# A change to a kernel

A Trainium2 kernel in raw Bass. Each change is traced through the code before it is run; then its result is given, and at the end why.

## The inputs

From the reference program:

~~~python
D_MODEL = 1024
BATCH = 1
SEQ = 2048
DEPTH = 1
MIX_WIDTH = D_MODEL
ATT_WIDTH = MIX_WIDTH // 2
CONV_WIDTH = MIX_WIDTH - ATT_WIDTH
ATT_HEADS = 4
ATT_DH = ATT_WIDTH // (2 * ATT_HEADS)
ATT_VH = 2 * ATT_DH
CONV_GROUPS = 8
CONV_K = 3
D_FF = ((8 * D_MODEL // 3 + 255) // 256) * 256
N_BUCKETS = 32
MAX_DISTANCE = 128
Q_BLOCK = 128
EPS = 1e-6
IN_WIDTH = 3 * ATT_WIDTH + 3 * CONV_WIDTH
kernel_name = 'hybrid_diffattn_shortconv_encoder'
_drawn_inputs = setup_inputs
def setup_inputs(seed: int = 0) -> dict:
    key = jax.random.key(seed)
    ks = jax.random.split(key, 20)
    f32 = jnp.float32
    nrm = lambda k, shape, scale: jax.random.normal(k, shape, f32) * scale
    return {
        'x': jax.random.normal(ks[0], (BATCH, SEQ, D_MODEL), f32),
        'norm_mix_g': 1.0 + nrm(ks[1], (DEPTH, D_MODEL), 0.02),
        'w_in': nrm(ks[2], (DEPTH, D_MODEL, IN_WIDTH), D_MODEL ** -0.5),
        'lambda_q1': nrm(ks[3], (DEPTH, ATT_DH), 0.1),
        'lambda_k1': nrm(ks[4], (DEPTH, ATT_DH), 0.1),
        'lambda_q2': nrm(ks[5], (DEPTH, ATT_DH), 0.1),
        'lambda_k2': nrm(ks[6], (DEPTH, ATT_DH), 0.1),
        'subln_g': 1.0 + nrm(ks[7], (DEPTH, ATT_VH), 0.02),
        'rel_bias': nrm(ks[8], (N_BUCKETS, ATT_HEADS), 0.5),
        'conv_w': nrm(ks[9], (DEPTH, CONV_K, CONV_WIDTH), CONV_K ** -0.5),
        'w_out': nrm(ks[10], (DEPTH, MIX_WIDTH, D_MODEL), MIX_WIDTH ** -0.5),
        'norm_ffn_g': 1.0 + nrm(ks[11], (DEPTH, D_MODEL), 0.02),
        'w_gate': nrm(ks[12], (DEPTH, D_MODEL, D_FF), D_MODEL ** -0.5),
        'w_up': nrm(ks[13], (DEPTH, D_MODEL, D_FF), D_MODEL ** -0.5),
        'w_down': nrm(ks[14], (DEPTH, D_FF, D_MODEL), D_FF ** -0.5),
        'final_g': 1.0 + nrm(ks[15], (D_MODEL,), 0.02),
    }
def setup_inputs(seed=0):
    import zlib
    import numpy as np
    out = dict(_drawn_inputs(seed))
    spreads = {}
    factors = {'lambda_q1': 4.691,
     'lambda_k1': 3.414,
     'lambda_q2': 8.0,
     'subln_g': 5.848,
     'norm_ffn_g': 4.87,
     'final_g': 2.859}
    for name, (base, spread) in spreads.items():
        noise = np.random.default_rng([zlib.crc32(name.encode()), seed]).standard_normal(out[name].shape)
        drawn = base * np.exp(spread * noise) if base else spread * noise
        out[name] = __import__('jax').numpy.asarray(drawn.astype(out[name].dtype))
    for name, factor in factors.items():
        out[name] = (out[name] * factor).astype(out[name].dtype)
    return out
~~~

## The kernel

This version passes the check below. Parts that the changes do not touch are left out, as marked.

~~~python
from contextlib import ExitStack
import concourse.bass as bass
from concourse import mybir
from concourse.alu_op_type import AluOpType as ALU
FP32 = mybir.dt.float32
F32R = mybir.dt.float32r
ACT = mybir.ActivationFunctionType
AXIS = mybir.AxisListType
P = 128
BANK = 512
SEQ, D = 2048, 1024
HEADS, DH = 4, 64
D_FF = 2816
EPS = 1e-6
LAM_INIT = 0.2
# ... lines 16 to 21 stand in the diff
F_CHUNKS = D_FF // P
TILES = SEQ // 2 // P
HALF = SEQ // 2
NEAR = 3 * P
LOWEST = -3.0e38
REACH = 256
def build(nc, x, norm_mix_g, w_in, lambda_q1, lambda_k1, lambda_q2, lambda_k2, subln_g, rel_bias, conv_w,
# ... lines 29 to 34 stand in the diff
    w_in_v = w_in[0].rearrange("(kt p) n -> p kt n", p=P)
    x_rows = x[0]
    with ExitStack() as kept:
        def sem(name):
            return kept.enter_context(nc.semaphore(name))
        def keep(name, shape, dt=FP32):
            return kept.enter_context(nc.sbuf_tensor(name, shape, dt))
        identity = keep("identity", [P, P])
        neg_half = keep("neg_half", [P, 4])
        bias_edges = keep("bias_edges", [P, HEADS, 2])
        neg_lambda = keep("neg_lambda", [P, 1])
# ... lines 46 to 71 stand in the diff
        rel_loaded, gain_loaded, const_loaded = map(sem, ("rel_loaded", "gain_loaded", "const_loaded"))
        identity_ready, rel_ready, bias_mm, bias_out, bias_stored = map(
            sem, ("identity_ready", "rel_ready", "bias_mm", "bias_out", "bias_stored"))
        lam_summed, lam_exped, lam_step = map(sem, ("lam_summed", "lam_exped", "lam_step"))
        w_loaded = [sem(f"w_loaded_{i}") for i in range(3)]
        x_loaded = [sem(f"x_loaded_{i}") for i in range(2)]
        w_hi_ready = sem("w_hi_ready")
        w_lo_ready = sem("w_lo_ready")
        sumsq_ready, mean_ready, rstd_ready = map(sem, ("sumsq_ready", "mean_ready", "rstd_ready"))
        u_ready = sem("u_ready")
        turned = sem("turned")
# ... lines 83 to 132 stand in the diff
        neg_max_ready, exp_ready, recip_ready, ratio_ready, scaled, mixed_ready = map(
            sem, ("neg_max_ready", "exp_ready", "recip_ready", "ratio_ready", "scaled", "mixed_ready"))
# ... lines 135 to 138 left out
        def exists(h, t, ahead=0):
            return not isinstance(h, int) or 0 <= 16 * h + t + ahead < 16 * HEADS
# ... lines 141 to 151 left out
        def turned_bank(h, t, index):
            return tile_turned[:, (groups_before(0, 16 * h + t if isinstance(h, int) else t) + index) % 2]
        def window_slice(t, half):
# ... lines 155 to 172 stand in the diff
        def back_buf(name, shape, dt=FP32, stack=back):
            return stack.enter_context(nc.sbuf_tensor(name, shape, dt))
        z_lo = ExitStack()
        z_t_lo = back_buf("z_t_lo", [P, KT, HALF], F32R, z_lo)
# ... lines 177 to 179 left out
        rows = back_buf("rows", [P, TILES, D])
# ... lines 181 to 224 left out
        block = kept.enter_context(nc.Block())
        @block.sync
        def _(sp):
            def load_weights(triple, r, column):
                sp.wait_ge(w_lo_ready, 3 * triple + r + 1)
                sp.dma_start(w_raw[:, r], w_in_v[:, :, bass.ds(column, P)]).then_inc(w_loaded[r], 16)
            def load_x(sb, j):
                sp.wait_ge(u_ready, 4 * sb + j + 1)
                rows = x_rows[sb * BANK + j * P:sb * BANK + (j + 1) * P, :] if isinstance(sb, int) else x_rows[bass.ds(sb * BANK + j * P, P), :]
# ... lines 234 to 244 left out
            for i, vec in enumerate((lambda_q1, lambda_k1, lambda_q2, lambda_k2)):
                sp.dma_start(lam_in[:, i], vec[0:1, :].to_broadcast([P, DH])).then_inc(const_loaded, 16)
            with nc.allow_non_contiguous_dma(reason="a few hundred elements, once"):
                sp.dma_start(subln_col[:, :], subln_g.rearrange("a p -> p a")).then_inc(const_loaded, 16)
                for g in range(CONV_GROUPS):
# ... lines 250 to 257 stand in the diff
                if not first:
                    store_first(sb - 1, 2)
# ... lines 260 to 264 left out
            store_first(SB - 2, 2)
            for r in range(3):
                load_weights(1, r, 3 * P + P * r)
# ... lines 268 to 284 stand in the diff
                    sp.dma_start(conv_dram[bass.ds(P * g, P), sb * BANK:(sb + 1) * BANK],
                                 conv_y[:, sb * BANK:(sb + 1) * BANK]).then_inc(conv_stored, 16)
            with sp.Fori(0, CONV_GROUPS - 1) as g:
                for r in range(3):
                    load_weights(g + QKV_TRIPLES + 1, r, P * g + CONV_FIRST[r] + P)
# ... lines 290 to 326 stand in the diff
                    load_v(head, tt)
                if t in (8, 9) and exists(h, 16):
                    sp.wait_ge(group_turned, groups_before(h, t - 2))
                    load_v(h + 1, t - 8)
                if t == 10 and exists(h, 16):
                    sp.wait_ge(window_ready, 3 * h + 2)
                    load_near(h + 1)
                if t % 4 == 3 and exists(h, t, -11):
                    sp.wait_ge(att_ready, 4 * h + t // 4 - 2 + 1)
# ... lines 336 to 345 stand in the diff
                for t in LATER:
                    attention_step(h, t)
            for t in LATER:
                attention_step(HEADS - 1, t)
            sp.wait_ge(att_stored, 16 + 16 * 16)
            def load_rows(half, i):
                sp.wait_ge(out_stored[i], 16 * half + 16)
                sp.dma_start(rows[:, i], x_rows[bass.ds(half * HALF + i * P, P), :]).then_inc(rows_loaded[i], 16)
# ... lines 354 to 394 left out
        def _(pool):
# ... lines 396 to 398 left out
            nc.gpsimd.affine_select(out=identity[:, :], in_=identity[:, :], compare_op=ALU.not_equal, fill=1.0,
                                    base=0, pattern=[[-1, P]], channel_multiplier=1).then_inc(identity_ready, 1)
# ... lines 401 to 424 left out
            with pool.Fori(0, 2) as half:
                for n in range(2):
                    for i in range(TILES):
                        pool.wait_ge(row_mean_ready, 2 * TILES * half + TILES * n + i + 1)
# ... lines 429 to 443 stand in the diff
                if isinstance(sb, int):
                    at = slice(sb * BANK + j * P, sb * BANK + (j + 1) * P)
                else:
                    nc.scalar.activation(carrier[:, j % 2:j % 2 + 1], identity[:, 0:1], ACT.Copy)
                    at = bass.ds(sb * BANK + j * P, P)
                nc.scalar.activation(u_t[0][:, :, at], u_turned[:, j % 2], ACT.Copy).then_inc(u_hi_ready, 1)
# ... lines 450 to 457 stand in the diff
                bias_vec = stage[:, h * BANK:(h + 1) * BANK]
                act.wait_ge(bias_mm, h + 1)
                nc.scalar.activation(bias_vec, projected[:, h * BANK:(h + 1) * BANK], ACT.Copy).then_inc(bias_out, 1)
                nc.scalar.activation(bias_edges[:, h], projected[:, h * BANK:(h + 1) * BANK:2 * REACH - 1],
                                     ACT.Copy).then_inc(bias_out, 1)
                act.wait_ge(bias_out, 2 * h + 1)
                act.dma_start(bias_dram[h], bias_vec).then_inc(bias_stored, 16)
# ... lines 465 to 487 left out
            with act.Fori(1, SB - 1) as sb:
                turn_next_block(sb, False)
            evacuate_first(SB - 2, 2)
# ... lines 491 to 505 stand in the diff
                    act.wait_ge(piece_ready, 12 * g + 12 * QKV_TRIPLES + 4 * r + 4)
                    split_weights(g + QKV_TRIPLES + 1, r)
            def fill_near(h):
                act.wait_ge(near_loaded, 16 * h + 16)
                nc.scalar.activation(window[:, HALF:HALF + NEAR], near_stage[:, :], ACT.Copy).then_inc(window_ready, 1)
            def fill_far(h, side):
# ... lines 512 to 528 stand in the diff
                nc.scalar.activation(rows, rows, ACT.Exp, bias=neg_max[:, t % 2, part:part + 1],
                                     accum_out=exp_sum[:, part, t % 16:t % 16 + 1]).then_inc(exp_ready, 1)
            def split_group(h, t, index):
                tile, q = step_groups(h, t)[index]
                act.wait_ge(group_turned, groups_before(h, t) + index + 1)
                if tile is None:
                    dst = v_part[0][:, 4 * q:4 * q + 4]
                else:
                    dst = a_t[0][:, 4 * q:4 * q + 4, tile % 4 * P:(tile % 4 + 1) * P]
                nc.scalar.activation(dst, turned_bank(h, t, index), ACT.Copy).then_inc(group_hi, 1)
            def attention_step(h, t):
# ... lines 540 to 547 left out
                for what in ACT_ORDER[t % 4].split():
# ... lines 549 to 552 left out
                    if what[0] == "g" and int(what[1]) < groups:
                        split_group(h, t, int(what[1]))
                    if what == "o" and exists(h, t, -8):
                        act.wait_ge(o_ready, 4 * h + t // 4 - 1)
                        if not exists(h, t):
# ... lines 558 to 580 stand in the diff
            fill_far(0, 0)
            for t in PROLOGUE:
                attention_step(0, t)
            with act.Fori(0, HEADS - 1) as h:
# ... lines 585 to 632 left out
            with act.Fori(0, 2) as half:
# ... lines 634 to 658 left out
                store_out(half, TILES - 3)
                store_out(half, TILES - 2)
# ... lines 661 to 666 stand in the diff
            dve.sem_inc(conv_evacuated, 4)
            dve.sem_inc(conv_stored, 16)
            dve.wait_ge(rel_loaded, 32)
            nc.vector.tensor_copy(rel_wide[:, :, :], rel_sb[:, :].rearrange("p (h o) -> p h o", o=1)
# ... lines 671 to 678 stand in the diff
                                        ALU.mult, ALU.add).then_inc(mean_ready, 1)
            def scale_x(sb, j):
                dve.wait_ge(rstd_ready, 4 * sb + j + 1)
                if not isinstance(sb, int) or j >= 2:
                    dve.wait_ge(turned, 4 * sb + j + 1)
                nc.vector.scalar_tensor_tensor(u_tile[:, j % 2], x_tile[:, j % 2], rstd[:, j:j + 1],
# ... lines 685 to 708 stand in the diff
            dve.wait_ge(const_loaded, 16 * N_CONST)
            nc.vector.tensor_scalar(subln_col[:, :], subln_col[:, :], 1.0 - LAM_INIT, None, ALU.mult)
            for i in range(2):
                nc.vector.tensor_tensor_reduce(out=lam_in[:, 2 * i], in0=lam_in[:, 2 * i], in1=lam_in[:, 2 * i + 1],
                                               op0=ALU.mult, op1=ALU.add, scale=1.0, scalar=0.0,
                                               accum_out=lam_sum[:, i:i + 1]).then_inc(lam_summed, 1)
            dve.wait_ge(lam_exped, 1)
# ... lines 716 to 727 stand in the diff
                    if r == 2:
                        dve.wait_ge(conv_evacuated, 4 + 12 * g + 8)
                        dve.wait_ge(conv_stored, 16 + 64 * g)
                        nc.vector.tensor_scalar(conv_y[:, :], stage[:, :], taps_of(g, 1), None, ALU.mult).then_inc(conv_step, 1)
                        dve.wait_ge(conv_step, 3 * g + 1)
                        nc.vector.scalar_tensor_tensor(conv_y[:, 1:SEQ], stage[:, 0:SEQ - 1], taps_of(g, 0),
                                                       conv_y[:, 1:SEQ], ALU.mult, ALU.add).then_inc(conv_step, 1)
# ... lines 735 to 738 left out
                    for sb in range(SB):
                        piece = slice(sb * BANK, (sb + 1) * BANK)
# ... lines 741 to 743 left out
                        elif r == 1:
                            dve.wait_ge(conv_evacuated, 4 + 12 * g + sb + 1)
                            nc.vector.tensor_tensor(stage[:, piece], projected[:, piece], stage[:, piece],
                                                    ALU.mult).then_inc(conv_evacuated, 1)
                        else:
                            nc.vector.tensor_tensor(conv_y[:, piece], projected[:, piece], conv_y[:, piece],
                                                    ALU.mult).then_inc(conv_evacuated, 1)
                    if not last:
                        split_weights(g + QKV_TRIPLES + 1, r)
            def taps_of(g, k):
# ... lines 754 to 783 stand in the diff
                                               in1=window[:, window_slice(t, half)], op0=ALU.add, op1=ALU.max,
                                               scale=1.0, scalar=LOWEST, accum_out=row_max[:, part, half:half + 1]).then_inc(bias_added, 1)
            def maximum(h, t, part):
                dve.wait_ge(bias_added, 2 + 64 * h + 4 * t + 2 * part + 2)
                nc.vector.reduce_max(neg_max[:, t % 2, part:part + 1], row_max[:, part], AXIS.X, negate=True).then_inc(neg_max_ready, 1)
            def split_group(h, t, index):
                tile, q = step_groups(h, t)[index]
                if tile is None:
                    at, parts = (slice(None), slice(4 * q, 4 * q + 4)), v_part
                else:
                    at, parts = (slice(None), slice(4 * q, 4 * q + 4), slice(tile % 4 * P, (tile % 4 + 1) * P)), a_t
                dve.wait_ge(group_hi, groups_before(h, t) + index + 1)
                nc.vector.tensor_tensor(parts[1][at], turned_bank(h, t, index), parts[0][at].bitcast(FP32), ALU.subtract).then_inc(group_lo, 1)
            def attention_step(h, t):
# ... lines 798 to 804 left out
                for what in DVE_ORDER[t % 4].split():
# ... lines 806 to 811 left out
                    if what == "r" and exists(h, t, -1):
                        tb, slot = (t - 1) % 16, (t - 1) % 2
# ... lines 814 to 816 left out
                        nc.vector.scalar_tensor_tensor(ratio[:, slot:slot + 1], exp_sum[:, 0, tb:tb + 1], neg_lambda[:, :],
                                                       recip_1[:, slot:slot + 1], ALU.mult, ALU.mult).then_inc(ratio_ready, 1)
                    if what == "h" and exists(h, t, -9):
                        back = (t // 4 - 2) % 4
                        dve.wait_ge(o_mean_ready, 4 * h + t // 4 - 1)
                        nc.vector.scalar_tensor_tensor(head_mean[:, :], sum_0_sq[:, 4 * back:4 * back + 4], EPS, o_norm[:, 0:4],
                                                       ALU.mult, ALU.add).then_inc(head_mean_ready, 1)
                    if what == "a" and exists(h, t, -11):
                        dve.wait_ge(spread_ready, 4 * h + t // 4 - 1)
# ... lines 826 to 843 stand in the diff
            with dve.Fori(0, HEADS - 1) as h:
                for t in LATER:
# ... lines 846 to 848 left out
            dve.sem_inc(m_lo_ready, 4)
            dve.sem_inc(y_added, 2)
# ... lines 851 to 866 left out
            def norm_rows(half, n, i):
                dve.wait_ge(row_rstd_ready, 2 * TILES * half + TILES * n + i + 1)
                gain, dst, done = ((ffn_gain, z_tile[:, i % 2], z_ready), (out_gain, rows[:, i], out_ready))[n]
                nc.vector.scalar_tensor_tensor(dst, rows[:, i], row_rstd[:, i:i + 1], gain[:, :],
                                               ALU.mult, ALU.mult).then_inc(done, 1)
            def split_z(half, i):
                dve.wait_ge(z_hi_ready, TILES * half + i + 1)
                at = slice(i * P, (i + 1) * P)
# ... lines 875 to 944 left out
        def _(pe):
# ... lines 946 to 1008 left out
            def turn_group(h, t, index):
# ... lines 1010 to 1015 left out
                for i in range(4):
                    if tile is None:
                        src = v_stage[:, q % 2, i * P:(i + 1) * P]
                    else:
                        src = exp_0[:, tile % 4, (4 * q + i) * P:(4 * q + i + 1) * P]
# ... lines 1021 to 1027 left out
                if e == 7:
                    last.then_inc(o_ready, 1)
            def units(h, t, ahead, n):
# ... lines 1031 to 1039 stand in the diff
                for what in PE_ORDER[t % 4].split():
                    n = int(what[1:] or 0)
                    if what[0] in "sS":
# ... lines 1043 to 1056 left out
                    if what == "R" and exists(h, t, -10):
                        pe.wait_ge(head_rstd_ready, 4 * h + t // 4 - 1)
                        for j in range(4):
                            last = nc.tensor.matmul(o_norm[:, j * P:(j + 1) * P], head_rstd[:, j:j + 1].to_broadcast([P, P]), identity[:, :],
                                                    start=True, stop=True)
                        last.then_inc(spread_ready, 1)
                for index in range(PE_ORDER[t % 4].count("g"), groups):
                    turn_group(h, t, index)
            pe.wait_ge(w_lo_ready, 3 + 24)
            for what in PE_ORDER[3].split():
                if what[0] == "S":
                    units(0, 0, 0, int(what[1:]))
            for t in PROLOGUE:
                attention_step(0, t)
            with pe.Fori(0, HEADS - 1) as h:
                for t in LATER:
                    attention_step(h, t)
            for t in LATER:
                attention_step(HEADS - 1, t)
            pe.sem_inc(y_ready, 2)
# ... lines 1077 to 1163 left out
~~~

## The check

Each version is built for the chip and then run in the instruction-level simulator with its race detector on. The run must end, and the outputs must be finite and agree with the reference within bounds. A version can fail by a data race, a semaphore race, a deadlock, NaN or inf, wrong values, a read of memory that it has not written, or a refusal by the build. The simulator fills memory that was never written with NaN and refuses most reads of bytes that still belong to an earlier tile. The race detector takes semaphore waits and drains, with what follows from them, as order. Queue order serves between TensorE's matmuls and transposes, except in the row-tile case below; on another engine it does not order a compute instruction's write after an earlier compute instruction's read, whatever the distance. It also counts as data races, when nothing orders them, two engines on one PSUM bank and 32-partition quadrant, reads included; two matmuls from different row tiles of one tiling mode into one bank and quadrant; and two Pool instructions in which different Q7 cores both read or both write the same 16 partitions, the cores being counted from each operand's start partition. A wait on an engine's compute instruction covers its earlier compute instructions. Most reads of SBUF or PSUM bytes last written under another tensor's name are refused, padding included.

## Change 1, to the kernel above

~~~diff
--- before.py
+++ after.py
@@ -16,6 +16,7 @@
 KT = D // P
 SB = SEQ // BANK
 QKV_TRIPLES = 4
+QK_TILES = 8
 CONV_GROUPS = SEQ // 4 // P
 CONV_FIRST = (2048, 2560, 1536)
 KEY_TILES = SEQ // P
@@ -29,6 +30,7 @@
           w_out, norm_ffn_g, w_gate, w_up, w_down, final_g, bucket_onehot, out):
     projected_dram = nc.dram_tensor("projected_t", (16, P, SEQ), FP32, kind="Internal").ap()
     qkv_dram = projected_dram[4:16]
+    qk_lo_dram = nc.dram_tensor("projected_qk_lo_t", (QK_TILES, P, SEQ), FP32, kind="Internal").ap()
     conv_dram = projected_dram[0:4].rearrange("g p s -> (g p) s")
     att_dram = nc.dram_tensor("att_t", (D // 2, SEQ), FP32, kind="Internal").ap()
     bias_dram = nc.dram_tensor("bias_vectors", (HEADS, P, 2 * REACH), FP32, kind="Internal").ap()
@@ -46,26 +48,28 @@
         subln_col = keep("subln_col", [P, 1])
         carrier = keep("carrier", [P, 4])
         front = ExitStack()
-        def buf(name, shape, dt=FP32):
-            return front.enter_context(nc.sbuf_tensor(name, shape, dt))
-        x_tile = buf("x_tile", [P, 2, D])
-        u_tile = buf("u_tile", [P, 2, D])
-        mix_gain = buf("mix_gain", [P, D])
-        u_t = [buf(f"u_t_{n}", [P, KT, SEQ], F32R) for n in ("hi", "lo")]
-        w_raw = buf("w_raw", [P, 3, KT, P])
-        w_part = [buf(f"w_part_{n}", [P, 3, KT, P], F32R) for n in ("hi", "lo")]
-        stage = buf("stage", [P, SEQ])
-        conv_y = buf("conv_y", [P, SEQ])
-        taps = buf("taps", [P, CONV_GROUPS, 3])
-        sumsq = buf("sumsq", [P, 4])
-        mean_eps = buf("mean_eps", [P, 4])
-        rstd = buf("rstd", [P, 4])
-        onehot = buf("onehot", [32, 2 * REACH])
-        rel_sb = buf("rel_sb", [32, HEADS])
-        rel_wide = buf("rel_wide", [32, HEADS, P])
-        lam_in = buf("lam_in", [P, 4, DH])
-        lam_sum = buf("lam_sum", [P, 2])
-        lam_exp = buf("lam_exp", [P, 2])
+        base = (nc.sbuf_base + 63) // 64 * 64
+        def placed(offset, name, shape, dt=FP32):
+            return nc.alloc_sbuf_tensor_at(name, shape, dt, offset=base + offset)
+        x_tile = placed(0, "x_tile", [P, 2, D])
+        u_tile = placed(8192, "u_tile", [P, 2, D])
+        mix_gain = placed(16384, "mix_gain", [P, D])
+        u_t = [placed(20480 + 65536 * n, f"u_t_{'hi' if n == 0 else 'lo'}", [P, KT, SEQ], F32R) for n in range(2)]
+        w_raw = placed(151552, "w_raw", [P, 3, KT, P])
+        w_part = [placed(163840 + 12288 * n, f"w_part_{'hi' if n == 0 else 'lo'}", [P, 3, KT, P], F32R) for n in range(2)]
+        stage = placed(188416, "stage", [P, SEQ])
+        conv_y = placed(196608, "conv_y", [P, SEQ])
+        onehot = placed(204800, "onehot", [32, 2 * REACH])
+        rel_wide = placed(206848, "rel_wide", [32, HEADS, P])
+        lam_in = placed(208896, "lam_in", [P, 4, DH])
+        taps = placed(209920, "taps", [P, CONV_GROUPS, 3])
+        sumsq = placed(209984, "sumsq", [P, 4])
+        mean_eps = placed(210016, "mean_eps", [P, 4])
+        rstd = placed(210048, "rstd", [P, 4])
+        rel_sb = placed(210080, "rel_sb", [32, HEADS])
+        lam_sum = placed(210112, "lam_sum", [P, 2])
+        lam_exp = placed(210144, "lam_exp", [P, 2])
+        first_lo = [stage[:, 3 * BANK:], conv_y[:, 2 * BANK:3 * BANK], conv_y[:, 3 * BANK:]]
         projected = front.enter_context(nc.psum_tensor("projected", [P, 4 * BANK], FP32))
         u_turned = front.enter_context(nc.psum_tensor("u_turned", [P, 2, KT, P], FP32))
         front.close()
@@ -83,50 +87,45 @@
         u_hi_ready = sem("u_hi_ready")
         u_lo_ready = sem("u_lo_ready")
         piece_ready = sem("piece_ready")
+        piece_hi_ready = sem("piece_hi_ready")
         piece_staged = sem("piece_staged")
         stored = [sem(f"stored_{i}") for i in range(4)]
+        lo_stored = [sem(f"lo_stored_{i}") for i in range(4)]
         conv_evacuated = sem("conv_evacuated")
         conv_step = sem("conv_step")
         conv_stored = sem("conv_stored")
         N_CONST = 4 + 1 + CONV_GROUPS
         mid = ExitStack()
-        def mid_buf(name, shape, dt=FP32):
-            return mid.enter_context(nc.sbuf_tensor(name, shape, dt))
-        exp_1 = mid_buf("exp_1", [P, 2, SEQ])
-        q_stage = mid_buf("q_stage", [P, 2, BANK])
-        a_t = [mid_buf(f"a_t_{n}", [P, KEY_TILES, BANK], F32R) for n in ("hi", "lo")]
-        k_sum = mid_buf("k_sum", [P, 2, 2, SEQ], F32R)
-        q_part = [mid_buf(f"q_part_{n}", [P, 2, 2, BANK], F32R) for n in ("hi", "lo")]
-        v_part = [mid_buf(f"v_part_{n}", [P, KEY_TILES, P], F32R) for n in ("hi", "lo")]
-        exp_0 = mid_buf("exp_0", [P, 4, SEQ])
-        window = mid_buf("window", [P, 2 * HALF + NEAR])
-        k_stage = mid_buf("k_stage", [P, 2, BANK])
-        v_stage = mid_buf("v_stage", [P, 2, BANK])
-        near_stage = mid_buf("near_stage", [P, NEAR])
-        o_t = mid_buf("o_t", [P, BANK])
-        o_sq = mid_buf("o_sq", [P, BANK])
-        att_out = mid_buf("att_out", [P, BANK])
-        mean_col = mid_buf("mean_col", [P, 1])
-        row_max = mid_buf("row_max", [P, 2, 2])
-        neg_max = mid_buf("neg_max", [P, 2, 2])
-        exp_sum = mid_buf("exp_sum", [P, 2, 16])
-        sum_0_sq = mid_buf("sum_0_sq", [P, 16])
-        recip_1 = mid_buf("recip_1", [P, 2])
-        ratio = mid_buf("ratio", [P, 2])
-        head_mean = mid_buf("head_mean", [P, 4])
-        head_rstd = mid_buf("head_rstd", [P, 4])
-        wait_pad = mid_buf("wait_pad", [P, 4])
+        k_sum = placed(0, "k_sum", [P, 2, 2, SEQ], F32R)
+        a_t = [placed(32768 + 32768 * n, f"a_t_{'hi' if n == 0 else 'lo'}", [P, KEY_TILES, BANK], F32R) for n in range(2)]
+        exp_0 = placed(98304, "exp_0", [P, 4, SEQ])
+        v_part = [placed(131072 + 8192 * n, f"v_part_{'hi' if n == 0 else 'lo'}", [P, KEY_TILES, P], F32R) for n in range(2)]
+        o_t = placed(147456, "o_t", [P, BANK])
+        o_sq = placed(149504, "o_sq", [P, BANK])
+        q_part = [placed(159744 - 8192 * n, f"q_part_{'hi' if n == 0 else 'lo'}", [P, 2, 2, BANK], F32R) for n in range(2)]
+        window = placed(167936, "window", [P, 2 * HALF + NEAR])
+        exp_1 = placed(177664, "exp_1", [P, 2, SEQ])
+        att_out = placed(194048, "att_out", [P, BANK])
+        v_stage = placed(202240, "v_stage", [P, 2, BANK])
+        near_stage = placed(206336, "near_stage", [P, NEAR])
+        mean_col = placed(210176, "mean_col", [P, 1])
+        row_max = placed(210208, "row_max", [P, 2, 2])
+        neg_max = placed(210240, "neg_max", [P, 2, 2])
+        exp_sum = placed(210272, "exp_sum", [P, 2, 16])
+        sum_0_sq = placed(210400, "sum_0_sq", [P, 16])
+        recip_1 = placed(210464, "recip_1", [P, 2])
+        ratio = placed(210496, "ratio", [P, 2])
+        head_mean = placed(210528, "head_mean", [P, 4])
+        head_rstd = placed(210560, "head_rstd", [P, 4])
+        wait_pad = placed(210592, "wait_pad", [P, 4])
         scores = mid.enter_context(nc.psum_tensor("scores", [P, 2, HALF], FP32))
         tile_turned = mid.enter_context(nc.psum_tensor("tile_turned", [P, 2, 4, P], FP32))
         o_sum = mid.enter_context(nc.psum_tensor("o_sum", [P, BANK], FP32))
         o_norm = mid.enter_context(nc.psum_tensor("o_norm", [P, BANK], FP32))
         mid.close()
-        q_loaded, k_loaded, near_loaded, att_stored = map(sem, ("q_loaded", "k_loaded", "near_loaded", "att_stored"))
-        first_k_loaded = sem("first_k_loaded")
+        k_loaded, near_loaded, att_stored = map(sem, ("k_loaded", "near_loaded", "att_stored"))
+        q_loaded = [sem(f"q_loaded_{i}") for i in range(2)]
         v_loaded = [sem(f"v_loaded_{i}") for i in range(2)]
-        q_hi_ready, k_hi_ready = sem("q_hi_ready"), sem("k_hi_ready")
-        q_ready = sem("q_ready")
-        k_ready = sem("k_ready")
         window_ready = sem("window_ready")
         scores_ready = sem("scores_ready")
         bias_added = sem("bias_added")
@@ -155,18 +154,20 @@
             start = HALF * half + 15 * P - P * (t % 16) - (14 * P - HALF)
             start = min(max(start, 0), HALF + NEAR)
             return slice(start, start + HALF)
+        def weight_scale(triple, r):
+            return DH ** -0.5 if isinstance(triple, int) and 3 * triple + r < HEADS else 1.0
         PROLOGUE, LATER = range(0, 8), range(8, 24)
-        K_LOAD_STEPS, K_SPLIT_STEPS = (8, 9, 11, 12), (9, 11, 12, 14)
+        K_LOAD_STEPS = (8, 9, 11, 12)
         PE_ORDER = ("s1 g0 g1 s2 s3 g2 g3 M",
                     "s0 s1 g0 g1 s2 g2 e0 s3 e1 g3 e2",
                     "s0 e3 g0 s1 g1 e4 s2 s3 e5 g2 R",
                     "s0 e6 g0 s1 g1 s2 g2 e7 s3 g3 g4 S0")
         ACT_ORDER = ("x1 g0 o g1 x0 g2 g3",
-                     "x1 g0 q g1 g2 x0 g3",
+                     "x1 g0 g1 g2 x0 g3",
                      "x1 g0 g1 x0 g2",
                      "x1 g0 g1 g2 x0 g3 g4")
         DVE_ORDER = ("b0 r b1 m0 g0 g1 b2 b3 g2 m1 g3",
-                     "b0 r g0 h b1 g1 m0 b2 g2 b3 q m1 g3",
+                     "b0 r g0 h b1 g1 m0 b2 g2 b3 m1 g3",
                      "b0 r b1 m0 g0 b2 g1 b3 m1 g2",
                      "a b0 r g0 b1 m0 g1 g2 b2 b3 m1 g3 g4")
         back = ExitStack()
@@ -250,8 +251,9 @@
                     sp.dma_start(taps[:, g], conv_w[0, :, g * P:(g + 1) * P].rearrange("k p -> p k")).then_inc(const_loaded, 16)
             def store_first(sb, r):
                 sp.wait_ge(piece_staged, 3 + 3 * sb + r + 1)
-                dst = qkv_dram[r, :, sb * BANK:(sb + 1) * BANK] if isinstance(sb, int) else qkv_dram[r, :, bass.ds(sb * BANK, BANK)]
-                sp.dma_start(dst, stage[:, r * BANK:(r + 1) * BANK]).then_inc(stored[r], 16)
+                rows = slice(sb * BANK, (sb + 1) * BANK) if isinstance(sb, int) else bass.ds(sb * BANK, BANK)
+                sp.dma_start(qkv_dram[r, :, rows], stage[:, r * BANK:(r + 1) * BANK]).then_inc(stored[r], 16)
+                sp.dma_start(qk_lo_dram[r, :, rows], first_lo[r]).then_inc(lo_stored[r], 16)
             def next_block(sb, first):
                 for j in range(4):
                     load_x(sb + 1, j)
@@ -268,17 +270,17 @@
             for r in range(3):
                 store_first(SB - 1, r)
             def store_qkv(t, r):
+                tile = 3 * t + r
                 for sb in range(SB):
+                    piece = slice(sb * BANK, (sb + 1) * BANK)
                     sp.wait_ge(piece_staged, 3 + 12 * t + 4 * r + sb + 1)
-                    sp.dma_start(qkv_dram[bass.ds(3 * t + r, 1), :, sb * BANK:(sb + 1) * BANK],
-                                 stage[:, sb * BANK:(sb + 1) * BANK]).then_inc(stored[sb], 16)
-            with sp.Fori(1, QKV_TRIPLES - 1) as t:
+                    sp.dma_start(qkv_dram[tile, :, piece], stage[:, piece]).then_inc(stored[sb], 16)
+                    if tile < QK_TILES:
+                        sp.dma_start(qk_lo_dram[tile, :, piece], conv_y[:, piece]).then_inc(lo_stored[sb], 16)
+            for t in range(1, QKV_TRIPLES):
                 for r in range(3):
-                    load_weights(t + 1, r, 3 * P * t + 3 * P + P * r)
+                    load_weights(t + 1, r, 3 * P * t + 3 * P + P * r if t + 1 < QKV_TRIPLES else CONV_FIRST[r])
                     store_qkv(t, r)
-            for r in range(3):
-                load_weights(QKV_TRIPLES, r, CONV_FIRST[r])
-                store_qkv(QKV_TRIPLES - 1, r)
             def store_conv(g):
                 for sb in range(SB):
                     sp.wait_ge(conv_evacuated, 4 + 12 * g + 8 + sb + 1)
@@ -290,37 +292,43 @@
                 store_conv(g)
             for sb in range(SB):
                 sp.wait_ge(stored[sb], 16 + 16 * ((4 if sb < 3 else 0) + 9))
-            for half in range(2):
-                sp.dma_start(q_stage[half * DH:(half + 1) * DH], qkv_dram[0, :, 0:BANK].rearrange("(c r) s -> r c s", c=2)
-                             ).then_inc(q_loaded, 16)
-                sp.dma_start(exp_1[half * DH:(half + 1) * DH], qkv_dram[HEADS].rearrange("(c r) s -> r c s", c=2)
-                             ).then_inc(first_k_loaded, 16)
-            store_conv(CONV_GROUPS - 1)
-            sp.wait_ge(conv_stored, 16 + 64 * CONV_GROUPS)
-            sp.wait_ge(bias_stored, 16 * HEADS)
-            sp.wait_ge(piece_ready, 12 * QKV_TRIPLES + 12 * CONV_GROUPS)
-            sp.wait_ge(u_lo_ready, 2 + 4 * SB)
-            def load_q(h, b):
-                sp.wait_ge(q_ready, 4 * h + b + 1)
-                for half in range(2):
-                    src = qkv_dram[bass.ds(h + b // 4, 1), :, (b % 4) * BANK:(b % 4 + 1) * BANK]
-                    sp.dma_start(q_stage[half * DH:(half + 1) * DH], src.rearrange("o (c r) s -> r (o c) s", c=2)).then_inc(q_loaded, 16)
+                sp.wait_ge(lo_stored[sb], 16 + 16 * ((4 if sb < 3 else 0) + 5))
+            def load_q(block):
+                h, b = block
+                for n, src in enumerate((qkv_dram, qk_lo_dram)):
+                    piece = src[bass.ds(h + b // 4, 1), :, (b % 4) * BANK:(b % 4 + 1) * BANK].rearrange("o (c r) s -> r (o c) s", c=2)
+                    for half in range(2):
+                        sp.dma_start(q_part[n][half * DH:(half + 1) * DH, b % 2].bitcast(FP32), piece).then_inc(q_loaded[b % 2], 16)
             def load_k(h, j):
-                sp.wait_ge(k_ready, 4 * h + j + 1)
-                for half in range(2):
-                    src = qkv_dram[bass.ds(h + HEADS, 1), :, j * BANK:(j + 1) * BANK]
-                    sp.dma_start(k_stage[half * DH:(half + 1) * DH], src.rearrange("o (c r) s -> r (o c) s", c=2)).then_inc(k_loaded, 16)
+                for n, src in enumerate((qkv_dram[HEADS:2 * HEADS], qk_lo_dram[HEADS:2 * HEADS])):
+                    piece = src[bass.ds(h, 1), :, j * BANK:(j + 1) * BANK].rearrange("o (c r) s -> r (o c) s", c=2)
+                    slot = k_sum[n * DH:(n + 1) * DH, bass.ds(h % 2, 1), :, j * BANK:(j + 1) * BANK]
+                    sp.dma_start(slot.rearrange("p o c s -> p (o c) s").bitcast(FP32), piece).then_inc(k_loaded, 16)
             def load_v(h, j):
                 sp.dma_start(v_stage[:, j % 2], qkv_dram[bass.ds(h + 2 * HEADS, 1), :, j * BANK:(j + 1) * BANK]).then_inc(v_loaded[j % 2], 16)
             def load_near(h):
                 row = bias_dram[bass.ds(h, 1), 0, 0:1]
                 sp.dma_start(near_stage[:, :], bass.AP(row.tensor, row.offset + P, [[2 * REACH - 1, P], [1, NEAR]])).then_inc(near_loaded, 16)
+            sp.wait_ge(u_lo_ready, 2 + 4 * SB)
+            sp.wait_ge(turned, 2 + 4 * SB)
+            for j in range(4):
+                load_k(0, j)
+            sp.wait_ge(w_lo_ready, 3 + 24)
+            load_q((0, 0))
+            store_conv(CONV_GROUPS - 1)
+            sp.wait_ge(bias_stored, 16 * HEADS)
+            load_near(0)
+            sp.wait_ge(piece_ready, 12 * QKV_TRIPLES + 12 * CONV_GROUPS)
+            load_q((0, 1))
+            sp.wait_ge(conv_stored, 16 + 64 * CONV_GROUPS)
+            load_v(0, 0)
+            load_v(0, 1)
             def attention_step(h, t):
                 tt = t % 16
                 head = h + t // 16
-                if t % 4 == 3 and exists(h, t, 5):
-                    load_q(h, t // 4 + 2)
                 if t in K_LOAD_STEPS and exists(h, 16):
+                    if t == K_LOAD_STEPS[0]:
+                        sp.wait_ge(scores_ready, 64 * h + 4 * t)
                     load_k(h + 1, K_LOAD_STEPS.index(t))
                 if tt in (2, 3) and exists(h, t):
                     sp.wait_ge(group_turned, groups_before(h, t + 1))
@@ -336,10 +344,9 @@
                     back = t // 4 - 2
                     sp.dma_start(att_dram[bass.ds(P * h + P * (back // 4), P), (back % 4) * BANK:(back % 4 + 1) * BANK],
                                  att_out[:, :]).then_inc(att_stored, 16)
-            load_near(0)
-            load_v(0, 0)
-            load_v(0, 1)
-            load_q(0, 1)
+                if t % 4 == 3 and exists(h, t, 5):
+                    sp.wait_ge(scores_ready, 64 * h + 4 * t + 4)
+                    load_q((h, t // 4 + 2))
             for t in PROLOGUE:
                 attention_step(0, t)
             with sp.Fori(0, HEADS - 1) as h:
@@ -429,15 +436,16 @@
                         nc.gpsimd.tensor_tensor(row_rstd[:, i:i + 1], row_mean[:, i:i + 1], neg_half[:, 0:1], ALU.pow).then_inc(row_rstd_ready, 1)
         @block.scalar
         def _(act):
-            act.sem_inc(piece_staged, 3)
             for i in range(4):
                 act.sem_inc(stored[i], 16)
             def split_weights(triple, r):
                 act.wait_ge(w_loaded[r], 16 * triple + 16)
-                nc.scalar.activation(w_part[0][:, r], w_raw[:, r], ACT.Copy).then_inc(w_hi_ready, 1)
+                nc.scalar.activation(w_part[0][:, r], w_raw[:, r], ACT.Copy, scale=weight_scale(triple, r)).then_inc(w_hi_ready, 1)
             def square(sb, j):
                 act.wait_ge(x_loaded[j % 2], 32 * sb + 16 * (j // 2) + 16)
-                nc.scalar.activation(conv_y[:, (j % 2) * D:(j % 2 + 1) * D], x_tile[:, j % 2], ACT.Square,
+                if not isinstance(sb, int) or sb or j:
+                    act.wait_ge(sumsq_ready, 4 * sb + j)
+                nc.scalar.activation(conv_y[:, 0:D], x_tile[:, j % 2], ACT.Square,
                                      accum_out=sumsq[:, j:j + 1]).then_inc(sumsq_ready, 1)
             def split_u(sb, j):
                 act.wait_ge(turned, 2 + 4 * sb + j + 1)
@@ -450,8 +458,8 @@
             def evacuate_first(sb, r):
                 act.wait_ge(piece_ready, 3 * sb + r + 1)
                 act.wait_ge(stored[r], 16 * sb + 16)
-                nc.scalar.activation(stage[:, r * BANK:(r + 1) * BANK], projected[:, r * BANK:(r + 1) * BANK],
-                                     ACT.Copy).then_inc(piece_staged, 1)
+                nc.scalar.activation(stage[:, r * BANK:(r + 1) * BANK].bitcast(F32R), projected[:, r * BANK:(r + 1) * BANK],
+                                     ACT.Copy).then_inc(piece_hi_ready, 1)
             square(0, 0)
             square(0, 1)
             for h in range(HEADS):
@@ -491,15 +499,20 @@
             for r in range(3):
                 evacuate_first(SB - 1, r)
                 split_weights(1, r)
-            def evacuate(t, r):
+            def split_piece(t, r):
                 for sb in range(SB):
                     act.wait_ge(piece_ready, 12 * t + 4 * r + sb + 1)
                     act.wait_ge(stored[sb], 16 + 16 * ((4 if sb < 3 else 0) - 3) + 48 * t + 16 * r)
-                    nc.scalar.activation(stage[:, sb * BANK:(sb + 1) * BANK], projected[:, sb * BANK:(sb + 1) * BANK],
-                                         ACT.Copy).then_inc(piece_staged, 1)
-            with act.Fori(1, QKV_TRIPLES) as t:
+                    if (t, r, sb) == (1, 0, 3):
+                        act.wait_ge(lo_stored[0], 16 + 64)
+                    nc.scalar.activation(stage[:, sb * BANK:(sb + 1) * BANK].bitcast(F32R), projected[:, sb * BANK:(sb + 1) * BANK],
+                                         ACT.Copy).then_inc(piece_hi_ready, 1)
+            for t in range(1, QKV_TRIPLES):
                 for r in range(3):
-                    evacuate(t, r)
+                    if 3 * t + r < QK_TILES:
+                        split_piece(t, r)
+                    else:
+                        act.wait_ge(piece_ready, 12 * t + 4 * r + 4)
                     split_weights(t + 1, r)
             with act.Fori(0, CONV_GROUPS - 1) as g:
                 for r in range(3):
@@ -512,17 +525,6 @@
                 at = HALF + NEAR if side else 0
                 nc.scalar.activation(window[:, at:at + HALF], bias_edges[:, bass.ds(h, 1), side].to_broadcast([P, HALF]),
                                      ACT.Copy).then_inc(window_ready, 1)
-            def split_q(h, b):
-                act.wait_ge(q_loaded, 128 * h + 32 * b + 32)
-                nc.scalar.activation(q_part[0][:, b % 2], q_stage[:, :, :], ACT.Copy, scale=DH ** -0.5).then_inc(q_hi_ready, 1)
-            def split_first_k(j):
-                nc.scalar.activation(k_sum[:, 0, :, j * BANK:(j + 1) * BANK], exp_1[:, :, j * BANK:(j + 1) * BANK],
-                                     ACT.Copy).then_inc(k_hi_ready, 1)
-            def split_k(h, j):
-                act.wait_ge(k_loaded, 128 * (h - 1) + 32 * j + 32)
-                nc.scalar.activation(carrier[:, 3:4], identity[:, 0:1], ACT.Copy)
-                nc.scalar.activation(k_sum[:, bass.ds(h % 2, 1), :, j * BANK:(j + 1) * BANK], k_stage[:, :, :],
-                                     ACT.Copy).then_inc(k_hi_ready, 1)
             def exponential(h, t, part):
                 rows = exp_0[:, t % 4] if part == 0 else exp_1[:, t % 2]
                 act.wait_ge(neg_max_ready, 32 * h + 2 * t + part + 1)
@@ -558,23 +560,13 @@
                             act.wait_ge(att_ready, 4 * h + t // 4 - 2)
                         nc.scalar.activation(o_t[:, :], o_sum[:, :], ACT.Copy)
                         nc.scalar.activation(o_sq[:, :], o_sum[:, :], ACT.Square).then_inc(o_sq_ready, 1)
-                    if what == "q" and exists(h, t, 3):
-                        split_q(h, t // 4 + 1)
                 for index in range(ACT_ORDER[t % 4].count("g"), groups):
                     split_group(h, t, index)
-                if t in K_SPLIT_STEPS and exists(h, 16):
-                    split_k(h + 1, K_SPLIT_STEPS.index(t))
                 if t == 15 and exists(h, 16):
                     act.wait_ge(bias_added, 2 + 64 * h + 4 * 14)
                     nc.scalar.activation(carrier[:, 1:2], identity[:, 0:1], ACT.Copy)
                     fill_far(h + 1, 1)
             act.wait_ge(piece_ready, 12 * QKV_TRIPLES + 12 * CONV_GROUPS)
-            split_q(0, 0)
-            act.wait_ge(first_k_loaded, 32)
-            for j in range(4):
-                split_first_k(j)
-            act.wait_ge(conv_stored, 16 + 64 * CONV_GROUPS)
-            act.wait_ge(conv_evacuated, 4 + 12 * CONV_GROUPS)
             act.wait_ge(w_lo_ready, 3 + 24)
             fill_far(0, 1)
             fill_near(0)
@@ -661,6 +653,9 @@
                 store_out(half, TILES - 1)
         @block.vector
         def _(dve):
+            dve.sem_inc(piece_staged, 3)
+            for i in range(4):
+                dve.sem_inc(lo_stored[i], 16)
             dve.sem_inc(w_lo_ready, 3)
             dve.sem_inc(u_ready, 2)
             dve.sem_inc(u_lo_ready, 2)
@@ -671,8 +666,8 @@
                                   .to_broadcast([32, HEADS, P])).then_inc(rel_ready, 1)
             def split_weights(triple, r):
                 dve.wait_ge(w_hi_ready, 3 * triple + r + 1)
-                nc.vector.tensor_tensor(w_part[1][:, r], w_raw[:, r], w_part[0][:, r].bitcast(FP32),
-                                        ALU.subtract).then_inc(w_lo_ready, 1)
+                nc.vector.scalar_tensor_tensor(w_part[1][:, r], w_raw[:, r], weight_scale(triple, r), w_part[0][:, r].bitcast(FP32),
+                                               ALU.mult, ALU.subtract).then_inc(w_lo_ready, 1)
             def mean(sb, j):
                 dve.wait_ge(sumsq_ready, 4 * sb + j + 1)
                 nc.vector.tensor_scalar(mean_eps[:, j:j + 1], sumsq[:, j:j + 1], 1.0 / D, EPS,
@@ -685,24 +680,38 @@
                                                mix_gain[:, :], ALU.mult, ALU.mult).then_inc(u_ready, 1)
             def split_u(sb, j):
                 dve.wait_ge(u_hi_ready, 4 * sb + j + 1)
-                at = slice(j * P, (j + 1) * P) if isinstance(sb, int) else bass.ds(sb * BANK + j * P, P)
+                at = slice(sb * BANK + j * P, sb * BANK + (j + 1) * P) if isinstance(sb, int) else bass.ds(sb * BANK + j * P, P)
                 nc.vector.tensor_tensor(u_t[1][:, :, at], u_turned[:, j % 2], u_t[0][:, :, at].bitcast(FP32),
                                         ALU.subtract).then_inc(u_lo_ready, 1)
-            def norm_block(sb, between):
+            def split_first(sb, r):
+                dve.wait_ge(piece_hi_ready, 3 * sb + r + 1)
+                dve.wait_ge(lo_stored[r], 16 * sb + 16)
+                nc.vector.tensor_tensor(first_lo[r].bitcast(F32R), projected[:, r * BANK:(r + 1) * BANK], stage[:, r * BANK:(r + 1) * BANK],
+                                        ALU.subtract).then_inc(piece_staged, 1)
+            def norm_block(sb, between=None, pieces=()):
                 mean(sb, 0)
                 mean(sb, 1)
                 scale_x(sb, 0)
                 scale_x(sb, 1)
                 mean(sb, 2)
+                if 2 in pieces:
+                    split_first(sb - 2, 2)
+                if 0 in pieces:
+                    split_first(sb - 1, 0)
                 split_u(sb, 0)
-                between(0)
+                if between:
+                    between(0)
                 scale_x(sb, 2)
                 mean(sb, 3)
                 split_u(sb, 1)
-                between(1)
+                if between:
+                    between(1)
                 scale_x(sb, 3)
+                if 1 in pieces:
+                    split_first(sb - 1, 1)
                 split_u(sb, 2)
-                between(2)
+                if between:
+                    between(2)
                 split_u(sb, 3)
             dve.wait_ge(gain_loaded, 16)
             norm_block(0, lambda r: split_weights(0, r))
@@ -716,12 +725,33 @@
             nc.vector.tensor_tensor(lam_sum[:, 0:1], lam_exp[:, 1:2], lam_exp[:, 0:1], ALU.subtract).then_inc(lam_step, 1)
             dve.wait_ge(lam_step, 1)
             nc.vector.tensor_scalar(neg_lambda[:, :], lam_sum[:, 0:1], -LAM_INIT, None, ALU.add).then_inc(lam_step, 1)
-            with dve.Fori(1, SB) as sb:
-                norm_block(sb, lambda r: None)
+            norm_block(1, pieces=(0, 1))
+            with dve.Fori(2, SB) as sb:
+                norm_block(sb, pieces=(0, 1, 2))
+            split_first(SB - 2, 2)
             for r in range(3):
+                split_first(SB - 1, r)
                 split_weights(1, r)
-            with dve.Fori(1, QKV_TRIPLES) as t:
+            def split_piece(t, r):
+                tile = 3 * t + r
+                for sb in range(SB):
+                    piece = slice(sb * BANK, (sb + 1) * BANK)
+                    if tile < QK_TILES:
+                        dve.wait_ge(piece_hi_ready, 12 * t + 4 * r + sb + 1)
+                        if (t, r) == (1, 0):
+                            for n in range(3):
+                                dve.wait_ge(lo_stored[n], 16 + 64)
+                        else:
+                            dve.wait_ge(lo_stored[sb], 16 + 16 * ((4 if sb < 3 else 0) - 3) + 48 * t + 16 * r)
+                        nc.vector.tensor_tensor(conv_y[:, piece].bitcast(F32R), projected[:, piece], stage[:, piece],
+                                                ALU.subtract).then_inc(piece_staged, 1)
+                    else:
+                        dve.wait_ge(piece_ready, 12 * t + 4 * r + sb + 1)
+                        dve.wait_ge(stored[sb], 16 + 16 * ((4 if sb < 3 else 0) - 3) + 48 * t + 16 * r)
+                        nc.vector.tensor_copy(stage[:, piece], projected[:, piece]).then_inc(piece_staged, 1)
+            for t in range(1, QKV_TRIPLES):
                 for r in range(3):
+                    split_piece(t, r)
                     split_weights(t + 1, r)
             def conv_group(g, last):
                 for r in range(3):
@@ -754,30 +784,18 @@
                 return taps[:, bass.ds(g, 1), k] if not isinstance(g, int) else taps[:, g, k:k + 1]
             for sb in range(SB):
                 dve.wait_ge(stored[sb], 16 + 16 * ((4 if sb < 3 else 0) + 9))
+                dve.wait_ge(lo_stored[sb], 16 + 16 * ((4 if sb < 3 else 0) + 5))
             with dve.Fori(0, CONV_GROUPS - 1) as g:
                 conv_group(g, False)
             conv_group(CONV_GROUPS - 1, True)
-            dve.sem_inc(q_ready, 1)
-            dve.sem_inc(k_ready, 1)
             dve.sem_inc(bias_added, 2)
             dve.sem_inc(group_lo, 2)
             dve.sem_inc(att_stored, 16)
-            def split_q(h, b):
-                dve.wait_ge(q_hi_ready, 4 * h + b + 1)
-                nc.vector.scalar_tensor_tensor(q_part[1][:, b % 2], q_stage[:, :, :], DH ** -0.5,
-                                               q_part[0][:, b % 2].bitcast(FP32), ALU.mult, ALU.subtract).then_inc(q_ready, 1)
-            def split_first_k(j):
-                upper = k_sum[DH:P, 0, :, j * BANK:(j + 1) * BANK]
-                dve.wait_ge(k_hi_ready, j + 1)
-                nc.vector.tensor_tensor(upper, exp_1[DH:P, :, j * BANK:(j + 1) * BANK], upper.bitcast(FP32),
-                                        ALU.subtract).then_inc(k_ready, 1)
-            def split_k(h, j):
-                upper = k_sum[DH:P, bass.ds(h % 2, 1), :, j * BANK:(j + 1) * BANK]
-                dve.wait_ge(k_hi_ready, 4 * h + j + 1)
-                nc.vector.tensor_tensor(upper, k_stage[DH:P, :, :], upper.bitcast(FP32), ALU.subtract).then_inc(k_ready, 1)
             def add_bias(h, t, unit):
                 part, half = divmod(unit, 2)
                 rows = exp_0[:, t % 4] if part == 0 else exp_1[:, t % 2]
+                if (t, unit) == (0, 2):
+                    dve.wait_ge(conv_stored, 16 + 64 * CONV_GROUPS)
                 dve.wait_ge(scores_ready, 64 * h + 4 * t + unit + 1)
                 nc.vector.memset(wait_pad[:, unit:unit + 1], 0.0)
                 nc.vector.tensor_tensor_reduce(out=rows[:, half * HALF:(half + 1) * HALF], in0=scores[:, unit % 2],
@@ -826,18 +844,10 @@
                         dve.wait_ge(att_stored, 64 * h + 16 * (t // 4 - 2) + 16)
                         nc.vector.scalar_tensor_tensor(att_out[:, :], o_t[:, :], subln_col[:, :], o_norm[:, :],
                                                        ALU.mult, ALU.mult).then_inc(att_ready, 1)
-                    if what == "q" and exists(h, t, 3):
-                        split_q(h, t // 4 + 1)
                 for index in range(DVE_ORDER[t % 4].count("g"), groups):
                     split_group(h, t, index)
-                if t in K_SPLIT_STEPS and exists(h, 16):
-                    split_k(h + 1, K_SPLIT_STEPS.index(t))
             dve.wait_ge(piece_ready, 12 * QKV_TRIPLES + 12 * CONV_GROUPS)
-            split_q(0, 0)
-            for j in range(4):
-                split_first_k(j)
             dve.wait_ge(conv_evacuated, 4 + 12 * CONV_GROUPS)
-            dve.wait_ge(conv_stored, 16 + 64 * CONV_GROUPS)
             nc.vector.memset(mean_col[:, :], 1.0 / P)
             for t in PROLOGUE:
                 attention_step(0, t)
@@ -1031,9 +1041,9 @@
                 tile = t + ahead
                 if exists(h, tile):
                     if n == 0 and tile % 4 == 0:
-                        pe.wait_ge(q_ready, 1 + 4 * h + tile // 4 + 1)
+                        pe.wait_ge(q_loaded[tile // 4 % 2], 64 * (2 * h + tile // 8 + 1))
                     if n == 0 and tile % 16 == 0:
-                        pe.wait_ge(k_ready, 1 + 4 * (h + tile // 16) + 4)
+                        pe.wait_ge(k_loaded, 128 * (h + tile // 16 + 1))
                     score_unit(h, tile, n)
             def attention_step(h, t):
                 groups = len(step_groups(h, t))
~~~

### Trace

1. Hunks in order.
- Constants: `QK_TILES = 8`; new DRAM tensor `qk_lo_dram` of shape (8, 128, 2048).
- `front` SBUF buffers move to fixed offsets from `base`; `first_lo` names stage bank 3 and conv_y banks 2 and 3.
- Semaphores `piece_hi_ready` and `lo_stored[4]` appear; q/k ready semaphores and `first_k_loaded` go; `q_loaded` becomes two.
- `mid` buffers move to fixed offsets; `q_stage` and `k_stage` go.
- `weight_scale` is added; the `q` entries leave the orders.
- SP stores hi and lo pieces, and loads q and k straight into `q_part` and `k_sum`.
- ACT: scaled weight split, `square` always into conv_y[0:D], hi pieces into stage.
- DVE: lo pieces, V copies, `norm_block(1)` made static, q/k splits removed.
- PE: `units` waits on `q_loaded` and `k_loaded`.

2. Space. The front fills 0 to 209920 without overlap: x 8192, u 8192, gain 4096, u_t 131072, w_raw 12288, w_part 24576, stage and conv_y 8192 each, onehot 2048, rel_wide 2048, lam_in 1024. Small buffers end at 210152. Mid small buffers run from 210176 to 210608. The printed keeps are 512+16+32+4+4+16 = 584 bytes, under 900 if padded. About 211500 against about 212,800 fits. Mid large buffers are disjoint: k_sum to 32768, a_t to 98304, exp_0 to 131072, v_part to 147456, o_t/o_sq to 151552, q_part to 167936, window to 177664, exp_1 to 194048, att_out to 196096, v_stage 202240 to 206336, near_stage to 207872.

3. Does `load_k(0, j)` destroy u_t while projections still run? Slot 0 of k_sum is bytes 0 to 16384, exactly x_tile plus u_tile. Only slot 1 reaches u_t, and `load_k(1)` comes after `piece_ready` 96. `sp.wait_ge(turned, 2 + 4 * SB)` covers all 16 transposes, which followed `u_ready`, which followed the squares. Safe.

4. Does `load_q((0, 0))` hit live weights? Hi slot 0 is 159744 to 163840 and lo slot 0 is 151552 to 155648, both in w_raw. `w_lo_ready` 27 is 3 plus 8 triples of 3 splits, so every reader is done. Block 1 touches w_part hi at 163840 and waits for `piece_ready` 96. near_stage lies on onehot and rel_wide, finished by `bias_stored`. v_stage lies on conv_y and onehot, after `conv_stored` 272. The window lies on w_part, and ACT waits for both `piece_ready` and `w_lo_ready`. exp_1 lies on w_part lo and stage; DVE waits `conv_evacuated` 52 first.

5. First phase. Block sb waits `lo_stored[r]` 16sb+16, with preincrement 16. Stage banks 0 to 2 hold hi; bank 3 and conv_y banks 2 and 3 hold lo; `square` writes only conv_y banks 0 and 1, and repeated junk writes are separated by `sumsq_ready`. Bias vectors also sat in stage bank 3. Whether ACT waits for their stores before `evacuate_first(0, 0)` is in left-out lines; it had to for banks 0 to 2.

6. `norm_block(1)` is now called with an int. `if not isinstance(sb, int) or j >= 2:` then drops the `turned` wait for scale_x(1, 0) and (1, 1), which overwrite u_tile slots read by transposes (0, 2) and (0, 3). A race? DVE has already passed split_u(0, 2) and split_u(0, 3): `u_hi_ready` 3 and 4, raised by ACT after `turned` 5 and 6. Those are the transposes in question, so the order follows. `split_u` now uses `sb * BANK + j * P`, so block 1 goes to its own columns.

7. Counts for triples 1 to 3. `piece_hi_ready` reaches 12, then 12t+4r+sb+1 up to 32 for tile 7. Tile 3, sb 0: stored 16+16+48 = 80, four earlier stores. Sb 3: 16, none; there ACT additionally waits `lo_stored[0]` 80, since bank 3 held lo of r=0. DVE waits all three `lo_stored` at 80. Tile 4, sb 3: 16-48+48+16 = 32, one store. Tile 8 copies: stored 16+16*(4+5) = 160 for sb 0, correct. Final lo waits are 4+5 or 5 stores. All met by SP.

8. Weight reuse: ACT's V branch waits `piece_ready` 12t+4r+4 before writing w_part; DVE follows `w_hi_ready`. Scale 1/8 applies to tiles 0 to 3, the q columns, in both hi and lo, and is exact. DVE subtracts after multiplying, so signs match.

9. Attention loads. Each q block makes four DMAs, 64 on `q_loaded[b % 2]`. Tile 0 waits 64, tile 4 waits 64 on the other, tile 8 waits 128, tile 16 waits 192. Block b+2 is issued after `scores_ready` 64h+4t+4 with t = 4b+3, so the slot is free and only one block is in flight per semaphore. K gives 8*16 = 128 per head; its overwrite waits 64h+32, past all scores of head h-1. Hi goes to partitions 0-63 and lo to 64-127, as before. Casting is avoided by `.bitcast(FP32)` on the destination.

10. The scores PSUM region reuses `projected`. Formerly `q_ready`, raised by a DVE instruction behind conv group 3, ordered PE behind DVE's reads of `projected`. Now q and k can land during that group. What still holds PE? `dve.sem_inc(bias_added, 2)` stands after `conv_group(CONV_GROUPS - 1, True)`; with two score slots, the offset 2 means the first score units wait on it. The body of `score_unit` is left out. The Trainium skill warns that a sequencer-only increment can fire on dispatch, before an engine finishes. Whether the checker takes this increment as covering DVE's earlier instructions is not settled by the printed lines; the check says a wait on an engine's instruction covers earlier ones. This place stays open, as the one weak order.

11. Deadlock in the first phase: DVE's `split_first(sb - 1, 0)` precedes its `split_u(sb, 0)`. ACT's order inside `turn_next_block` is left out; a cycle would need ACT to evacuate after split_u(sb, 2). Nothing printed shows that. The later SP waits need only scores whose q, k and v were loaded earlier.

12. Weighing: values, counts, slots and space agree. The riskiest new access is PE's first score write over `projected`, held by `dve.sem_inc(bias_added, 2)` behind the last conv group. If that increment does not count, a PSUM data race comes first. The forecast is a pass, with that as the main doubt.

Verdict before the run: it passes the check (chance of passing: 58 in 100).

### Result

The version failed with a data race.

~~~text
PsumBankConflict: PSUM bank conflict (core 0): PE WRITE(scores) and the earlier DVE READ(projected) both use PSUM bank 0, partitions 0-31, and nothing orders them: the earlier instruction is DVE instruction #185 and engine PE is only synchronized with DVE instructions through #184.
Prior Instruction I-3174 : DVE TensorTensor wait:S[piece_ready]>=93 out=[dt.float32@conv_y_58_set:[[2048, 128], [1, 512]]] in=[dt.float32@projected_set:[[2048, 128], [1, 512]], dt.float32@conv_y_58_set:[[2048, 128], [1, 512]]] op=AluOpType.mult  update:S[conv_evacuated]++1
Current Instruction I-6070 :  PE Matmult wait:S[bias_added]>=1 out=[dt.float32@scores_set:[[2048, 128], [1, 512]]] in=[dt.float32r@k_sum_69_set:[[8192, 128], [1, 512]], dt.float32r@q_part_hi_77_set:[[2048, 128], [1, 128]]] start_tensor_calc=True stop_tensor_calc=False tile_size=(128, 128) tile_position=(0, 0) 
~~~

## Trying a fix

Step 10 found this: PE's write of scores, released by `bias_added` >= 1, is ordered only through DVE #184, while #185 may still read projected. The sequencer's `sem_inc` covers no unfinished instruction. PE needs the last group's evacuations complete: `conv_evacuated` 52, waited before its first score; later units inherit it.

~~~diff
--- before.py
+++ after.py
@@ -1074,4 +1074,5 @@
                     turn_group(h, t, index)
             pe.wait_ge(w_lo_ready, 3 + 24)
+            pe.wait_ge(conv_evacuated, 4 + 12 * CONV_GROUPS)
             for what in PE_ORDER[3].split():
                 if what[0] == "S":
~~~

Count 52 is the one DVE itself awaits after the last group, and it is raised by completed reads of all four banks. DVE needs only projection pieces that PE issued earlier, and the stores of earlier groups, so no cycle appears. No buffer changes. The main doubt is a second fault: the left-out back buffers now lie over other mid buffers, and their loads may rest on the old layout. Chance of passing: 77 in 100.

The patched version passed the check.

The run confirms that waiting for 52 closes the reported fault and that no second one shows under this check; the patched version was not run on a chip. It cures the fault. The first unit fills half of `scores`, banks 0 and 1, and by itself needs only 50; the second fills banks 2 and 3 and needs 52. The one wait serves both, and orders the first unit behind two reads that it does not meet. The forecast's overlaid back buffers were a guess at left-out lines.

## Why change 1 failed

The rule comes from the Trainium skill's PSUM page: an increment shows that a read has finished when it rides on the reading instruction; a sequencer's own increment can fire earlier. Before the change, `q_ready` 2 and `k_ready` 5 counted tensor instructions issued behind those reads. On the chip two engines in one bank and quadrant at the same time raise `PSUM_COLLISION`; harm is possible there (not run).

The trace in hindsight. Step 10 reached the right place but was wrong to call it unsettled by the printed lines. A bare `sem_inc` is attached to no DVE engine instruction, so the check's sentence "A wait on an engine's compute instruction covers its earlier compute instructions" does not reach it.

Step 12 then wrongly called its riskiest access held by that increment, and forecast a pass with no line that closes it.

The printed code showed the contrast: the removed `.then_inc(q_ready, 1)` and `.then_inc(k_ready, 1)` sat on tensor instructions, the surviving increment on none, and the new waits on `q_loaded` and `k_loaded` count DMAs that SP may issue before the last evacuation. The patched version takes its order from `conv_evacuated`, whose last increments sit on the reads of `projected`.

To carry over. When a change removes waits on a producer's instruction-attached increments, list every hazard they ordered, including reuse of a PSUM bank under another name. A bare `sem_inc` left behind the last reader does not show that the reader has finished, unless the engine has first waited for an increment that shows it, or drained.
